# A change to a kernel

A Trainium2 kernel in raw Bass. Each change is traced through the code before it is run; then its result is given, and at the end why.

## The inputs

From the reference program:

~~~python
D_MODEL = 1024
BATCH = 1
SEQ = 256
DEPTH = 2
LRU_WIDTH = D_MODEL // 2
LRU_HEADS = 8
LRU_HEAD_DIM = LRU_WIDTH // LRU_HEADS
CONV_WIDTH = 4
LRU_C = 8.0
RWKV_WIDTH = D_MODEL // 2
RWKV_HEAD_DIM = 64
RWKV_HEADS = RWKV_WIDTH // RWKV_HEAD_DIM
DECAY_LORA = 64
AAA_LORA = 64
GATE_LORA = 128
RWKV_IN = 3 * RWKV_WIDTH + DECAY_LORA + AAA_LORA + GATE_LORA
EVEN_IN = 2 * LRU_WIDTH + RWKV_IN
GN_EPS = 64e-5
DIFF_HEAD_DIM = 64
DIFF_HEADS = D_MODEL // (2 * DIFF_HEAD_DIM)
DIFF_V_DIM = 2 * DIFF_HEAD_DIM
QKV_DIM = 2 * DIFF_HEADS * 2 * DIFF_HEAD_DIM + DIFF_HEADS * DIFF_V_DIM
ROPE_DIM = DIFF_HEAD_DIM // 4
ROPE_THETA = 500000.0
Q_BLOCK = 128
FFN_DIM = 2816
N_EXPERTS = 8
TOP_K = 2
EXPERT_DIM = 3584
RMS_EPS = 1e-6
F32 = jnp.float32
GRID_W = 64
CTX_LEN = 256
QBLK = 128
ROPE_THETA_2 = 10000.0
EPS = 1e-6
POOL_GROUPS = 4
POOL_CH = 64
POOL_DIM = POOL_GROUPS * POOL_CH
POOL_WINDOWS = (2, 4, 8, 16)
HEAD_DIM = 64
GQA_HEADS = 12
GQA_KV_HEADS = 4
MLA_HEADS = 8
MLA_V = 64
def setup_inputs(seed=0):
    out = dict(first_inputs(seed))
    for name, value in second_inputs(seed + 1).items():
        if name != "x":
            out[name + "_2"] = value
    return out
def setup_inputs(seed=0):
    import zlib
    import numpy as np
    out = dict(_drawn_inputs(seed))
    spreads = {}
    factors = {'e_gate_a_b': 8.0,
     'e_gate_x_b': 8.0,
     'e_k_k': 4.963,
     'e_k_a': 2.825,
     'e_gn_w': 3.714,
     'e_gn_b': 3.824,
     'o_k_norm': 3.162,
     'o_lambda_q1': 2.693,
     'o_subln': 3.998,
     'ctx_2': 3.295,
     'l0_ada_b_2': 4.057,
     'l0_norm_mix_2': 5.975,
     'l0_norm_ffn_2': 2.684,
     'l0_pool_scale_2': 5.824,
     'l0_q_gain_2': 8.0,
     'l0_k_gain_2': 8.0,
     'l1_ada_b_2': 4.533,
     'l1_norm_mix_2': 8.0,
     'l1_norm_ffn_2': 2.964,
     'l1_mla_q_a_gain_2': 8.0,
     'l1_mla_kv_a_gain_2': 8.0,
     'l1_mla_w_uq_2': 4.619,
     'l1_mla_q_gain_2': 8.0,
     'l1_mla_k_gain_2': 8.0,
     'l1_na_q_gain_2': 8.0,
     'l1_na_k_gain_2': 8.0,
     'l1_na_rpb_2': 40.765}
    for name, (base, spread) in spreads.items():
        noise = np.random.default_rng([zlib.crc32(name.encode()), seed]).standard_normal(out[name].shape)
        drawn = base * np.exp(spread * noise) if base else spread * noise
        out[name] = jnp.asarray(drawn.astype(out[name].dtype))
    for name, factor in factors.items():
        out[name] = (out[name] * factor).astype(out[name].dtype)
    return out
~~~

## The kernel

This version passes the check below. Parts that the changes do not touch are left out, as marked.

~~~python
import math
import numpy as np
import concourse.bass as bass
from concourse import mybir
from contextlib import ExitStack
P = 128
D = 1024
KD = D // P
T = 256
NT = T // P
F_FFN = 2816
N_EXP = 8
F_EXP = 3584
RING = 4
SLOT = 3 * D
FBLK = 128
NB_FFN = F_FFN // FBLK
NB_EXP = F_EXP // FBLK
# ... lines 19 to 37 left out
FIRST = {}
N_SLOTS = 0
for _name, _n in STREAM:
    FIRST[_name] = N_SLOTS
# ... lines 42 to 48 left out
CAP = P
# ... lines 50 to 75 left out
def program(nc, x_in, ctx_in, pos_in, pack_in, const_in, band_in, bias_in, stream_in, out):
# ... lines 77 to 83 left out
    MUL, ADD, SUB, MAX, MIN = ALU.mult, ALU.add, ALU.subtract, ALU.max, ALU.min
    ctx = ExitStack()
    with ctx:
# ... lines 87 to 97 left out
        with nc.sbuf_tensor("arena", [P, ARENA], f32) as arena:
# ... lines 99 to 101 left out
        r_low = sb("r_low", LOW, f32r)
        sb("arena_between", PARTS0 - LOW)
        r_high = sb("r_high", 29696 - PARTS0, f32r)
        psum = ctx.enter_context(nc.psum_tensor("psum", [P, 8, 512], f32))
        sems = {}
        def sem(name):
            if name not in sems:
                sems[name] = ctx.enter_context(nc.semaphore(name))
            return sems[name]
        w_ready = [sem(f"w_ready{r}") for r in range(RING)]
        w_used = [sem(f"w_used{r}") for r in range(RING)]
        e_ready = [sem(f"expert_ready{r}") for r in range(RING)]
        e_used = [sem(f"expert_used{r}") for r in range(RING)]
        def ar(o, n, spec=None, **kw):
            assert o + n <= ARENA, (o, n, ARENA)
            v = arena[:, o:o + n]
            return v.rearrange(spec, **kw) if spec else v
        def parts(o, n, spec, **kw):
            v = r_low[:, o:o + n] if o < PARTS0 else r_high[:, o - PARTS0:o - PARTS0 + n]
            return v.rearrange(spec, **kw)
# ... lines 122 to 127 left out
        def cst(name):
            o, n = CONST[name]
            return const[:, o:o + n]
        ident = cst("ident")
        slot_of = [ring[:, r * SLOT:(r + 1) * SLOT] for r in range(RING)]
        x_tm = x[:, :].rearrange("p (j d) -> p j d", j=NT)
        xc_tm = xc[:, :].rearrange("p (j d) -> p j d", j=NT)
        mod = [mods[:, 96 * l:96 * l + 96].rearrange("p (c n) -> p c n", n=2) for l in range(2)]
        def ge(layer, which, cond, c):
            o = ((layer * 2 + which) * 2 + cond) * 8 + c
            return geff[:, o:o + 1]
        O_XN, O_HT, O_W = 0, 2048, 6144
        xn = ar(O_XN, 2048, "p (j d) -> p j d", j=NT)
        hT = ar(O_HT, 4096, "p (k t) -> p k t", k=KD)
        counts = {}
        def step(eng, ins, name):
            ins.then_inc(sem(name), 1)
            counts[name] = counts.get(name, 0) + 1
            eng.wait_ge(sem(name), counts[name])
        def slot_ready(pe, n):
            pe.wait_ge(w_ready[n % RING], 16 * (n // RING + 1))
        def slot_used(eng, n):
            eng.wait_ge(w_used[n % RING], n // RING + 1)
# ... lines 151 to 159 left out
        ss, ctx_rstd = sm("ss", 4), sm("ctx_rstd", 2)
# ... lines 161 to 163 left out
        def inverse_root_dve(dve, ssq, width):
            n = ssq.shape[1]
            step(dve, dve.tensor_scalar(mean_sq[:, 0:n], ssq, 1.0 / width, 1e-6, MUL, ADD), "rms_in")
            dve.wait_ge(sem("rms_out"), counts["rms_in"])
            step(dve, dve.reciprocal(inv_rms[:, 0:n], inv_rms[:, 0:n]), "dve_step")
            return inv_rms[:, 0:n]
        def root_act(act, n):
# ... lines 171 to 177 stand in the diff
            rstd = inverse_root_dve(dve, ss[:, 0:NT if rstd_ctx is None else 2 * NT], D)
            if rstd_ctx is not None:
                step(dve, dve.tensor_copy(rstd_ctx, rstd[:, NT:2 * NT]), "dve_step")
            dve.tensor_scalar(xn[:, 0, :], src[:, 0, :], rstd[:, 0:1], None, MUL)
            step(dve, dve.tensor_scalar(xn[:, 1, :], src[:, 1, :], rstd[:, 1:2], None, MUL), "norm_xn")
            if meanwhile:
                meanwhile()
# ... lines 185 to 191 stand in the diff
                    ins.then_inc(sem("norm_half"), 1)
            step(dve, ins, "norm_hT")
        def ctx_squares_dve(dve):
            dve.wait_ge(sem("ctx_in"), 32)
# ... lines 196 to 206 stand in the diff
        O_SPLIT = 11264
        w_hi, w_lo = [parts(O_SPLIT + i * 4 * D, 4 * D, "p (b n) -> p b n", b=2) for i in range(2)]
        d_hi, d_lo = [parts(O_SPLIT + (8 + 4 * i) * D, 4 * D, "p (b n) -> p b n", b=4)
                      for i in range(2)]
        x_hi, x_lo = [parts(o, 2048, "p (k t) -> p k t", k=KD) for o in (0, 27648)]
        def blocks(name, n, bank, o, ready, used, hi, lo):
            def pair(at):
# ... lines 214 to 217 left out
        def place(ph, t0, b0, i, it):
            return (ph + i) % RING, it + (t0 + (ph + i) // RING), it * RING + (b0 + i)
        def turns(nb):
            return (nb - 4) // RING, 2 + (nb - 4) // RING * RING
        def gate_up_pe(pe, f, at, i):
            r, turn, blk = at
# ... lines 224 to 236 left out
        def down_pe(pe, f, at, i, first, last):
            r, turn, blk = at
            s, b, tiles = f["name"], i % 2, f["n"] // P
            pe.wait_ge(sem(s + "_h"), blk + 1)
            pe.wait_ge(f["used"][r], turn + 1)
            for j in range(tiles):
                for hf in range(2):
                    dst = psum[:, f["bank"] - 2 * tiles + 2 * j + hf, :]
                    hi, lo = [d[:, i % 4, hf * 512:(hf + 1) * 512] for d in (d_hi, d_lo)]
                    h_hi, h_lo = f["h_hi"][:, b, j * P:(j + 1) * P], f["h_lo"][:, b, j * P:(j + 1) * P]
                    pe.matmul(dst, h_hi, hi, start=first, stop=False)
                    pe.matmul(dst, h_hi, lo, start=False, stop=False)
                    ins = pe.matmul(dst, h_lo, hi, start=False, stop=last)
            ins.then_inc(sem(s + "_dn"), 1)
# ... lines 251 to 269 left out
        def split_act(act, f, at, i):
            r, turn, blk = at
            act.wait_ge(f["ready"][r], turn * 16 + 16)
            for part in range(2):
                act.activation(w_hi[:, i % 2, part * D:part * D + D], slot_of[r][:, part * D:part * D + D], ACT.Copy)\
                   .then_inc(sem(f["name"] + "_w_hi"), 1)
            if i >= 4 or f.get("ahead"):
                act.wait_ge(sem(f["name"] + "_dn"), blk - 3 + f.get("ahead", 0))
            act.activation(d_hi[:, i % 4, :], slot_of[r][:, 2 * D:3 * D], ACT.Copy).then_inc(sem(f["name"] + "_w_hi"), 1)
        def silu_act(act, f, at, i):
            r, turn, blk = at
            s, b = f["name"], i % 2
            act.wait_ge(sem(s + "_gu"), blk + 1)
            if i >= 2:
                act.wait_ge(sem(s + "_h"), blk - 1)
            act.activation(f["silu"][:, b, :], psum[:, f["bank"] + b, 0:f["n"]], ACT.Silu).then_inc(sem(s + "_silu"), 1)
# ... lines 286 to 300 left out
        def split_dve(dve, f, at, i):
            r, turn, blk = at
            for part in range(3):
                o = part * D
                hi, lo = [w[:, i % 2, o:o + D] if part < 2 else d[:, i % 4, :] for w, d in ((w_hi, d_hi), (w_lo, d_lo))]
                dve.wait_ge(sem(f["name"] + "_w_hi"), blk * 3 + (part + 1))
                ins = dve.tensor_tensor(lo, slot_of[r][:, o:o + D], hi.bitcast(f32), SUB)
                if part == 1:
                    ins.then_inc(sem(f["name"] + "_w_lo"), 1)
            ins.then_inc(f["used"][r], 1)
        def hidden_dve(dve, f, at, i):
            r, turn, blk = at
            s, n, b = f["name"], f["n"], i % 2
            dve.wait_ge(sem(s + "_silu"), blk + 1)
            up = psum[:, f["bank"] + b, n:2 * n]
            dve.tensor_tensor(f["h"][:, b, :], f["silu"][:, b, :], up, MUL)
            dve.tensor_tensor(f["h_hi"][:, b, :], f["silu"][:, b, :], up, MUL).then_inc(sem(s + "_h_hi"), 1)
            dve.wait_ge(sem(s + "_h_hi"), blk + 1)
            dve.tensor_tensor(f["h_lo"][:, b, :], f["h"][:, b, :], f["h_hi"][:, b, :].bitcast(f32), SUB)\
               .then_inc(sem(s + "_h"), 1)
# ... lines 321 to 337 left out
        swiglu = blocks("ffn", T, 4, O_W, w_ready, w_used, x_hi, x_lo)
        def ffn_at(name, q, i):
            return place(FIRST[name] % RING, FIRST[name] // RING, q * NB_FFN, i, 0)
        def ffn_pe(pe, q, name, spread=None):
            n0 = FIRST[name]
            pe.wait_ge(sem("x_lo"), q + 1)
            blocks_pe(pe, swiglu, n0 % RING, n0 // RING, q * NB_FFN, NB_FFN, spread)
        def ffn_act(act, k, q, name):
# ... lines 346 to 354 stand in the diff
            def ahead():
                split_dve(dve, swiglu, ffn_at(name, q, 0), 0)
# ... lines 357 to 369 stand in the diff
        def add_tokens(dve, dst, scale_row=None, tmp=None):
            for j in range(NT):
                src = psum[:, 2 * j:2 * j + 2, :].rearrange("p b n -> p (b n)")
                if scale_row is not None:
# ... lines 374 to 394 stand in the diff
            dve.wait_ge(sem("out_tile"), tiles_out[0])
        def square_sum_dve(dve, src, j):
            step(dve, dve.tensor_tensor_reduce(xn[:, j, :], src[:, j, :], src[:, j, :], 1.0, 0.0, MUL, ADD,
                                               ss[:, j:j + 1]), "dve_step")
        def add_tile_dve(dve, dst, j, src, scale_row=None, tmp=None):
            if scale_row is not None:
                step(dve, dve.tensor_tensor(tmp, src, scale_row, MUL), "dve_step")
                src = tmp
            step(dve, dve.tensor_tensor(dst[:, j, :], dst[:, j, :], src, ADD), "dve_step")
        def out_x_dve(dve, n0, scale_row=None, tmp=None):
            for j in range(NT):
                if j + 1 < NT:
                    out_tile_dve(dve)
                else:
                    slot_used(dve, n0 + 2)
                add_tile_dve(dve, x_tm, j, psum[:, 2 * j:2 * j + 2, :].rearrange("p b n -> p (b n)"), scale_row, tmp)
                square_sum_dve(dve, x_tm, j)
# ... lines 412 to 418 left out
            act.activation(scT, vec("cond", 0, 16), ACT.Silu).then_inc(sem("ada_silu"), 1)
# ... lines 420 to 426 left out
        def ada_pe(pe, l, s0, s1):
# ... lines 428 to 431 left out
            for s in range(s0, s1):
# ... lines 433 to 440 left out
                ins.then_inc(w_used[n % RING], 1)
        def ada_rows_act(act, l, slots=ADA_SLOTS):
            slot_used(act, ada_slot(l, slots - 1))
            act.activation(ada_rows[l], psum[:, 6 + l, 0:COLS], ACT.Copy).then_inc(sem("ada_rows"), 1)
# ... lines 445 to 459 left out
                step(dve, dve.tensor_reduce(dst, parts_ps, AX.X, ADD), "dve_step")
            step(dve, dve.tensor_tensor(mod[l], mod[l], b, ADD), "dve_step")
# ... lines 462 to 466 left out
                    step(dve, dve.scalar_tensor_tensor(geff[:, o:o + 8], sc, 1.0, g, ADD, MUL), "dve_step")
# ... lines 468 to 493 left out
                pe.wait_ge(sem("norm_hT"), 1)
# ... lines 495 to 525 left out
            def S(ins, name="dve_step"):
                step(dve, ins, name)
# ... lines 528 to 556 left out
            def S(ins, name="dve_step"):
                step(dve, ins, name)
# ... lines 559 to 619 left out
            def S(ins, name="dve_step"):
                step(dve, ins, name)
# ... lines 622 to 882 left out
            def S(ins, name="dve_step"):
                step(dve, ins, name)
# ... lines 885 to 912 left out
            def S(ins, name="dve_step"):
                step(dve, ins, name)
# ... lines 915 to 956 left out
            def S(ins, name="dve_step"):
                step(dve, ins, name)
# ... lines 959 to 976 left out
        def split_proj(tag, name, widths, tiles, n, hi, lo, x, x_ready, piece0, done, turn=0, mm0=0):
# ... lines 978 to 994 left out
        def piece_dve(dve, f, i):
            src, hi, lo = piece(f, i)
            dve.wait_ge(sem("piece_hi"), f["piece0"] + i + 1)
            dve.tensor_tensor(lo, src, hi.bitcast(f32), SUB).then_inc(sem("piece_lo"), 1)
        def first_pieces_act(act, f):
            act.wait_ge(sem("ffn_dn"), f["done"])
            for i in range(f["n"]):
                piece_act(act, f, i)
        def first_pieces_dve(dve, f, i0, i1):
            for i in range(i0, i1):
                piece_dve(dve, f, i)
# ... lines 1006 to 1013 left out
                b, tiles = 4 * ((s + f["turn"]) % 2), f["tiles"][s]
# ... lines 1015 to 1024 left out
                    pe.wait_ge(sem("px_lo"), f["x_ready"][s])
# ... lines 1026 to 1029 left out
                    for j in range(f["tiles"][s]):
# ... lines 1031 to 1037 left out
                    ins.then_inc(w_used[(f["n0"] + s) % RING] if half else sem("piece_mm"), 1)
# ... lines 1039 to 1041 left out
            step(dve, dve.tensor_tensor(sq, v, v, MUL), "dve_step")
            step(dve, dve.tensor_reduce(ssq, sq, AX.X, ADD), "dve_step")
            rstd = inverse_root_dve(dve, ssq, width)
            step(dve, dve.tensor_tensor(v, v, rstd.unsqueeze(2).to_broadcast([P, groups, width]), MUL), "dve_step")
            if gain is not None:
                step(dve, dve.tensor_tensor(v, v, gain.unsqueeze(1).to_broadcast([P, groups, width]), MUL), "dve_step")
        def rope_dve(dve, x1, x2, cos, sin, tmp, shape):
            a, b = tmp
            step(dve, dve.tensor_tensor(a, x1, sin, MUL), "dve_step")
            step(dve, dve.tensor_tensor(b, x2, sin, MUL), "dve_step")
            step(dve, dve.tensor_tensor(x1, x1, cos, MUL), "dve_step")
            step(dve, dve.tensor_tensor(x2, x2, cos, MUL), "dve_step")
            step(dve, dve.tensor_tensor(x1, x1, b, SUB), "dve_step")
            step(dve, dve.tensor_tensor(x2, x2, a, ADD), "dve_step")
# ... lines 1056 to 1077 left out
            def S(ins, name="dve_step"):
                step(dve, ins, name)
# ... lines 1080 to 1108 left out
            def S(ins, name="dve_step"):
                step(dve, ins, name)
            for half in range(2):
                ks = slice(4 * half, 4 * half + 4)
                dve.wait_ge(sem("px_hi"), half + 1)
                dve.tensor_tensor(x_lo[:, ks, :], hT[:, ks, 0:T], x_hi[:, ks, :].bitcast(f32), SUB)\
                   .then_inc(sem("px_lo"), 1)
# ... lines 1116 to 1160 left out
            act.wait_ge(sem("norm_tr"), 12)
            for half, ready in ((slice(0, 4), "norm_half"), (slice(4, 8), "norm_hT")):
                act.wait_ge(sem(ready), 3)
                act.activation(x_hi[:, half, :], hT[:, half, 0:T], ACT.Copy).then_inc(sem("px_hi"), 1)
# ... lines 1165 to 1245 left out
        before = ar(8960, P)
# ... lines 1247 to 1277 left out
        def moe_gate_up_pe(pe, at, i, wait_h=True, chunk=None, ctx_part=None):
# ... lines 1279 to 1316 left out
            pe.wait_ge(sem("norm_hT"), 4)
# ... lines 1318 to 1392 left out
        def moe_act(act):
# ... lines 1394 to 1400 left out
            def visit(v, more):
                def at(i, it=0):
                    return place(0, v * G_EXP, v * NB_EXP, i, it)
                def stage(i, it=0, chunk=None, ctx_part=None):
# ... lines 1405 to 1409 left out
                    if chunk is not None:
                        act.wait_ge(sem("moe_gu"), at(i, it)[2] + 1)
                        act.activation(xe[:, chunk, :], psum[:, 6 + i % 2, 3 * P:4 * P], ACT.Copy,
                                       scale=vec("o_ln_ffn", chunk))
# ... lines 1414 to 1444 left out
        def moe_xe_dve(dve, v):
            dve.wait_ge(sem("moe_gather"), 2 * v + 1)
            gain = vec("o_ln_ffn", 0, 4).unsqueeze(2).to_broadcast([P, 4, CAP])
# ... lines 1448 to 1453 left out
        def moe_hidden_dve(dve, at, i):
            r, turn, blk = at
# ... lines 1456 to 1460 left out
        def moe_lo_dve(dve, at, i):
            r, turn, blk = at
# ... lines 1463 to 1467 left out
            def S(ins, name="dve_step"):
                step(dve, ins, name)
# ... lines 1470 to 1518 left out
        def moe_dve(dve):
# ... lines 1520 to 1525 left out
            def visit(v, more):
# ... lines 1527 to 1549 left out
                if more:
                    dve.wait_ge(sem("moe_xe_hi"), v + 2)
                    dve.tensor_tensor(xe_lo, xe, xe_hi.bitcast(f32), SUB).then_inc(sem("moe_xe"), 1)
# ... lines 1553 to 1561 left out
            for j in range(NT):
                dve.wait_ge(sem("moe_sum"), j + 1)
                step(dve, dve.tensor_copy(x_tm[:, j, :], psum[:, 2 * j:2 * j + 2, :].rearrange("p b n -> p (b n)")),
# ... lines 1565 to 1581 stand in the diff
        def attn_slots(n):
            return range(n + 3)
        def attn_pe(pe, units, probs, pT):
# ... lines 1585 to 1597 left out
            def turn(n):
# ... lines 1599 to 1624 left out
        def attn_act(act, units, probs, pT, scale):
            u0 = at_n["act"]
            at_n["act"] += len(units)
            def exps(n):
# ... lines 1629 to 1632 left out
                for i in range(2):
                    ins = act.activation(probs[:, b, i, 0:keys], psum[:, 2 * b + i, 0:keys], ACT.Exp,
                                         bias=at_mx[:, 2 * b + i:2 * b + i + 1], scale=scale,
                                         accum_out=at_rs[:, 2 * b + i:2 * b + i + 1])
                ins.then_inc(sem("at_exp"), 1)
            def turned(n):
# ... lines 1639 to 1642 left out
                act.activation(pT[:, b, :, 0:keys // P, :],
                               psum[:, 4 + 2 * b:6 + 2 * b, 0:keys].rearrange("p i (c q) -> p i c q", q=P),
                               ACT.Copy).then_inc(sem("at_tev"), 1)
# ... lines 1646 to 1660 left out
            def S(ins, name="dve_step"):
                step(dve, ins, name)
# ... lines 1663 to 1677 left out
                if s:
                    normalise(s - 1)
# ... lines 1680 to 1693 stand in the diff
                    (1152, (("l0_k_gain_2", 2),)), (256, (("l0_q_gain_2", 2),)))
        L0_PIECE0 = 2 * N_QKV
        n_l0 = FIRST["l0_in"]
        HALF = KD // 2 * COLS
        l0_hi, l0_lo = [parts(o, 4 * HALF, "p (b n) -> p b n", b=4) for o in (12288, 18432)]
# ... lines 1699 to 1707 left out
        def l0_piece_act(act, i):
# ... lines 1709 to 1713 left out
            act.activation(hi, src, ACT.Copy).then_inc(sem("piece_hi"), 1)
        def l0_piece_dve(dve, i):
            src, hi, lo = l0_piece(i)
            dve.wait_ge(sem("piece_hi"), L0_PIECE0 + i + 1)
            dve.tensor_tensor(lo, src, hi.bitcast(f32), SUB).then_inc(sem("piece_lo"), 1)
        def l0_lo_dve(dve, cond, ks, turn):
            dve.wait_ge(sem("l0_x_hi"), turn)
# ... lines 1721 to 1725 left out
        def l0_units():
            out = []
            for j in range(4):
                keys = 4 * P if j < 2 else 2 * P
                k0 = 4 * P - keys
                for p in range(6):
# ... lines 1732 to 1734 left out
                    out.append({"keys": keys, "bias": None,
                                "q": [gQT[64 * i:64 * i + 64, p, j * P:(j + 1) * P] for i in range(2)],
                                "k": [gKT[64 * i:64 * i + 64, kv[i] // 2, k0:4 * P] for i in range(2)],
# ... lines 1738 to 1744 stand in the diff
            q, cond = L0_UNITS[u]
            pe.wait_ge(sem("l0_x_lo"), 1 if cond else 3)
# ... lines 1747 to 1763 left out
            else:
                ins.then_inc(w_used[l0_slot(q) % RING], 1)
# ... lines 1766 to 1788 left out
        def l0_pe(pe):
# ... lines 1790 to 1812 left out
            pe.wait_ge(sem("q_fm"), 3)
            pe.wait_ge(sem("k_fm"), 2)
# ... lines 1815 to 1825 stand in the diff
            for j in range(NT):
                act.wait_ge(sem("moe_x"), j + 1)
                act.activation(l0_xn[:, j, :], x_tm[:, j, :], ACT.Square, accum_out=ss[:, j:j + 1])\
                   .then_inc(sem("x_squares"), 1)
            root_act(act, NT)
# ... lines 1831 to 1833 left out
            for half, ready in ((slice(0, 4), "norm_half"), (slice(4, 8), "norm_hT")):
                act.wait_ge(sem(ready), 5)
                act.activation(l0_x[0][0][:, half, :], hT[:, half, 0:T], ACT.Copy).then_inc(sem("l0_x_hi"), 1)
# ... lines 1837 to 1853 left out
            act.activation(gQT[:, 1:6, :], psum[:, 1:6, :], ACT.Copy).then_inc(sem("q_fm"), 1)
            act.wait_ge(sem("pool_d"), 2)
            act.activation(dT.rearrange("p m c t -> p m (c t)"), psum[:, 0:2, :], ACT.Copy).then_inc(sem("pool_dev"), 1)
            act.wait_ge(sem("l0_q0"), 1)
            act.activation(gQT[:, 0, :], psum[:, 2, :], ACT.Copy).then_inc(sem("q_fm"), 1)
            attn_act(act, l0_units(), g_probs, g_pT, 0.125)
        def l0_heads_dve(dve, q):
            def S(ins, name="dve_step"):
                step(dve, ins, name)
# ... lines 1863 to 1868 left out
            rstd = inverse_root_dve(dve, hn_ss[:, 0:4 * n], 64).rearrange("p (j g) -> p j g", j=4)
# ... lines 1870 to 1877 left out
            dve.sem_inc(sem("l0_heads"), 1)
        def l0_dve(dve):
            def S(ins, name="dve_step"):
                step(dve, ins, name)
# ... lines 1882 to 1896 left out
            S(dve.tensor_copy(gKT, psum[:, 6:8, :]), "k_fm")
# ... lines 1898 to 1912 stand in the diff
            n = groups * half
# ... lines 1914 to 1916 left out
        fB, fdiag, ftmp = ar(8192, 1024), ar(9216, 1024), ar(10240, 1024)
        def gated_ffn_pe(pe, g, q, name):
            ffn_pe(pe, q, name, lambda: spread_pe(pe, g, fdiag))
        def gated_ffn_dve(dve, g, k, q, layer, cond, dst, name):
            ffn_norm_dve(dve, k, q, name, dst, lambda c: ge(layer, 1, cond, c),
# ... lines 1922 to 1927 stand in the diff
        m_in = ar(6144, 4 * L1_IN, "p (j n) -> p j n", j=4)
# ... lines 1929 to 1938 left out
        m_pT = ar(4096, 2048, "p (u i b q) -> p u i b q", u=2, i=2, b=4)
# ... lines 1940 to 1961 stand in the diff
        def mla_units():
            return [{"keys": 4 * P, "bias": None,
# ... lines 1964 to 1977 left out
        def l1_pe(pe):
# ... lines 1979 to 1999 left out
            ins.then_inc(w_used[n % RING], 1)
# ... lines 2001 to 2009 left out
            ins.then_inc(w_used[n % RING], 1)
# ... lines 2011 to 2039 left out
            spread_pe(pe, 4, l1_diag)
# ... lines 2041 to 2047 stand in the diff
               .then_inc(sem("l1_act"), 1)
            for _ in range(NT):
                root_act(act, 8)
            slot_used(act, FIRST["l1_ukv"])
            act.activation(mkv.rearrange("p j (h n) -> p (j h) n", h=2), psum[:, :, :], ACT.Copy)\
# ... lines 2053 to 2059 left out
            act.activation(mkT[0:96], psum[0:96, :, :], ACT.Copy).then_inc(sem("l1_act"), 1)
# ... lines 2061 to 2063 left out
            act.activation(nkT, psum[:, 2:6, :], ACT.Copy).then_inc(sem("l1_act"), 1)
            attn_act(act, na_units(), m_probs, m_pT, 1.0)
        def l1_dve(dve):
# ... lines 2067 to 2073 stand in the diff
            def heads(at, name, tiles):
                for j in tiles:
                    head_norm_dve(dve, m_in[:, j, at:at + 512].rearrange("p (g d) -> p g d", g=8),
                                  scr.rearrange("p (g d) -> p g d", g=8), 8, 64, mat(name))
            for s in range(len(W_L1) - 1):
# ... lines 2079 to 2085 left out
                elif s == 3:
                    low(C_CKV, 256, 4)
                    dve.sem_inc(sem("l1_dve"), 1)
# ... lines 2089 to 2104 left out
            dve.sem_inc(sem("l1_dve"), 1)
# ... lines 2106 to 2113 left out
            dve.sem_inc(sem("l1_dve"), 1)
# ... lines 2115 to 2123 left out
        def _(sp):
# ... lines 2125 to 2127 left out
            for r in range(RING):
                sp.dma_start(slot_of[r], stream_in[r]).then_inc(w_ready[r], 16)
# ... lines 2130 to 2132 left out
            with sp.Fori(1, min(G_MOE, g_end)) as g:
                for r in range(RING):
                    sp.wait_ge(w_used[r], g)
                    sp.dma_start(slot_of[r], stream_in[g * RING + r]).then_inc(w_ready[r], 16)
            for r in range(RING):
                sp.wait_ge(w_used[r], G_MOE)
                sp.dma_start(slot_of[r], stream_in[MOE_SLOT0 + r]).then_inc(e_ready[r], 16)
            with sp.Fori(1, (N_EXP - 1) * G_EXP) as g:
                for r in range(RING):
                    sp.wait_ge(e_used[r], g)
                    sp.dma_start(slot_of[r], stream_in[g * RING + (MOE_SLOT0 + r)]).then_inc(e_ready[r], 16)
# ... lines 2144 to 2151 left out
            for r in range(RING):
                sp.wait_ge(e_used[r], n_visits * G_EXP)
                sp.dma_start(slot_of[r], stream_in[G_MOE * RING + r]).then_inc(w_ready[r], 16)
            with sp.Fori(G_MOE + 1, g_end) as g:
                for r in range(RING):
                    sp.wait_ge(w_used[r], g)
                    sp.dma_start(slot_of[r], stream_in[g * RING + r]).then_inc(w_ready[r], 16)
# ... lines 2159 to 2162 left out
        def _(pe):
# ... lines 2164 to 2177 left out
            norm_pe(pe, 2)
            diff_pe(pe)
# ... lines 2180 to 2193 stand in the diff
            ada_act(act)
            root_act(act, NT)
            act.wait_ge(sem("lru_dve"), 1)
            act.activation(lexp, lz, ACT.Exp, scale=-1.0).then_inc(sem("lru_act"), 1)
# ... lines 2198 to 2208 left out
            ffn_act(act, 1, 0, "e_ffn")
            first_pieces_act(act, qkv_split)
            root_act(act, NT)
            diff_act(act)
# ... lines 2213 to 2228 stand in the diff
            dve.wait_ge(sem("pack_in"), 32)
            norm_dve(dve, 0, x_tm, lambda c: vec("e_ln_mix", c), None, 0)
# ... lines 2231 to 2249 left out
            norm_dve(dve, 3, x_tm, lambda c: vec("o_ln_ffn", c), None, 0, None, True)
            moe_dve(dve)
# ... lines 2252 to 2265 stand in the diff
    def put(name, a):
        o, n = CONST[name]
# ... lines 2268 to 2288 left out
        src = np.arange(T)[:, None]
# ... lines 2290 to 2321 left out
        at = 0
# ... lines 2323 to 2395 left out
~~~

## The check

Each version is built for the chip and then run in the instruction-level simulator with its race detector on. The run must end, and the outputs must be finite and agree with the reference within bounds. A version can fail by a data race, a semaphore race, a deadlock, NaN or inf, wrong values, a read of memory that it has not written, or a refusal by the build. The simulator fills memory that was never written with NaN and refuses most reads of bytes that still belong to an earlier tile. The race detector takes semaphore waits and drains, with what follows from them, as order. Queue order serves between TensorE's matmuls and transposes, except in the row-tile case below; on another engine it does not order a compute instruction's write after an earlier compute instruction's read, whatever the distance. It also counts as data races, when nothing orders them, two engines on one PSUM bank and 32-partition quadrant, reads included; two matmuls from different row tiles of one tiling mode into one bank and quadrant; and two Pool instructions in which different Q7 cores both read or both write the same 16 partitions, the cores being counted from each operand's start partition. A wait on an engine's compute instruction covers its earlier compute instructions. Most reads of SBUF or PSUM bytes last written under another tensor's name are refused, padding included.

## Change 1, to the kernel above

~~~diff
--- before.py
+++ after.py
@@ -171,7 +171,7 @@
             roots[0] += 1
             act.wait_ge(sem("rms_in"), roots[0])
             act.activation(inv_rms[:, 0:n], mean_sq[:, 0:n], ACT.Sqrt).then_inc(sem("rms_out"), 1)
-        def norm_dve(dve, k, src, gain, shift, off, meanwhile=None, summed=False, xn=xn, rstd_ctx=None):
+        def norm_dve(dve, k, src, gain, shift, off, meanwhile=None, summed=False, xn=xn, rstd_ctx=None, bank=0):
             for j in range(0 if summed else NT):
                 step(dve, dve.tensor_tensor_reduce(xn[:, j, :], src[:, j, :], src[:, j, :], 1.0, 0.0, MUL, ADD,
                                                    ss[:, j:j + 1]), "dve_step")
@@ -185,7 +185,7 @@
             for c in range(KD):
                 if c % 2 == 0:
                     dve.wait_ge(sem("norm_tr"), 4 * k + c // 2 + 1)
-                src_ps = psum[:, c // 2, (c % 2) * T:(c % 2) * T + T]
+                src_ps = psum[:, bank + c // 2, (c % 2) * T:(c % 2) * T + T]
                 ins = dve.tensor_scalar(hT[:, c, off:off + T], src_ps, gain(c), shift(c) if shift else None, MUL,
                                         *([ADD] if shift else []))
                 if c == KD // 2 - 1:
@@ -196,11 +196,11 @@
             for j in range(NT):
                 step(dve, dve.tensor_tensor_reduce(xn[:, j, :], xc_tm[:, j, :], xc_tm[:, j, :], 1.0, 0.0, MUL, ADD,
                                                    ss[:, NT + j:NT + j + 1]), "dve_step")
-        def norm_pe(pe, k, xn=xn):
+        def norm_pe(pe, k, xn=xn, bank=0):
             pe.wait_ge(sem("norm_xn"), k + 1)
             for c in range(KD):
                 for j in range(NT):
-                    ins = pe.transpose(psum[:, c // 2, (c % 2) * T + j * P:(c % 2) * T + j * P + P],
+                    ins = pe.transpose(psum[:, bank + c // 2, (c % 2) * T + j * P:(c % 2) * T + j * P + P],
                                        xn[:, j, c * P:(c + 1) * P], ident)
                 if c % 2:
                     ins.then_inc(sem("norm_tr"), 1)
@@ -346,9 +346,7 @@
             n0 = FIRST[name]
             split_act(act, swiglu, ffn_at(name, q, 0), 0)
             act.wait_ge(sem("norm_tr"), 4 * k + 4)
-            for half, ready in ((slice(0, 4), "norm_half"), (slice(4, 8), "norm_hT")):
-                act.wait_ge(sem(ready), k + 1)
-                act.activation(x_hi[:, half, :], hT[:, half, 0:T], ACT.Copy).then_inc(sem("x_hi"), 1)
+            ffn_x_hi_act(act, swiglu, 0, k + 1)
             split_act(act, swiglu, ffn_at(name, q, 1), 1)
             blocks_act(act, swiglu, n0 % RING, n0 // RING, q * NB_FFN, NB_FFN)
         def ffn_norm_dve(dve, k, q, name, src, gain, shift, also=None, summed=False, rstd_ctx=None):
@@ -357,13 +355,22 @@
                 if also:
                     also()
             norm_dve(dve, k, src, gain, shift, 0, ahead, summed, rstd_ctx=rstd_ctx)
-        def ffn_dve(dve, q, name, spread=None):
-            n0 = FIRST[name]
+        def ffn_x_hi_act(act, f, cond, ready=None):
+            for half in range(2):
+                ks = slice(4 * half, 4 * half + 4)
+                if ready:
+                    act.wait_ge(sem(("norm_half", "norm_hT")[half]), ready)
+                act.activation(f["x_hi"][:, ks, :], hT[:, ks, T * cond:T * cond + T], ACT.Copy).then_inc(sem("x_hi"), 1)
+        def ffn_x_lo_dve(dve, f, q, cond):
             for half in range(2):
                 ks = slice(4 * half, 4 * half + 4)
                 dve.wait_ge(sem("x_hi"), 2 * q + half + 1)
-                ins = dve.tensor_tensor(x_lo[:, ks, :], hT[:, ks, 0:T], x_hi[:, ks, :].bitcast(f32), SUB)
+                ins = dve.tensor_tensor(f["x_lo"][:, ks, :], hT[:, ks, T * cond:T * cond + T],
+                                        f["x_hi"][:, ks, :].bitcast(f32), SUB)
             ins.then_inc(sem("x_lo"), 1)
+        def ffn_dve(dve, q, name, spread=None):
+            n0 = FIRST[name]
+            ffn_x_lo_dve(dve, swiglu, q, 0)
             split_dve(dve, swiglu, ffn_at(name, q, 1), 1)
             blocks_dve(dve, swiglu, n0 % RING, n0 // RING, q * NB_FFN, NB_FFN, spread)
             dve.wait_ge(sem("ffn_dn"), (q + 1) * NB_FFN)
@@ -374,21 +381,23 @@
                     step(dve, dve.tensor_tensor(tmp, src, scale_row, MUL), "dve_step")
                     src = tmp
                 step(dve, dve.tensor_tensor(dst[:, j, :], dst[:, j, :], src, ADD), "dve_step")
+        def out_tile_pe(pe, n0, lhs, j, first, last):
+            for k in range(KD):
+                n = n0 + k // 3
+                if first and k % 3 == 0:
+                    slot_ready(pe, n)
+                w = slot_of[n % RING]
+                for hf in range(2):
+                    o = (k % 3) * D + hf * 512
+                    ins = pe.matmul(psum[:, 2 * j + hf, :], lhs(k)[:, j * P:(j + 1) * P], w[:, o:o + 512],
+                                    start=(k == 0), stop=(k == KD - 1))
+                if last and (k % 3 == 2 or k == KD - 1):
+                    ins.then_inc(w_used[n % RING], 1)
+            if not last:
+                ins.then_inc(sem("out_tile"), 1)
         def out_proj_pe(pe, n0, lhs, tiles):
             for t, j in enumerate(tiles):
-                for k in range(KD):
-                    n = n0 + k // 3
-                    if t == 0 and k % 3 == 0:
-                        slot_ready(pe, n)
-                    w = slot_of[n % RING]
-                    for hf in range(2):
-                        o = (k % 3) * D + hf * 512
-                        ins = pe.matmul(psum[:, 2 * j + hf, :], lhs[:, k, j * P:(j + 1) * P], w[:, o:o + 512],
-                                        start=(k == 0), stop=(k == KD - 1))
-                    if t + 1 == len(tiles) and (k % 3 == 2 or k == KD - 1):
-                        ins.then_inc(w_used[n % RING], 1)
-                if t + 1 < len(tiles):
-                    ins.then_inc(sem("out_tile"), 1)
+                out_tile_pe(pe, n0, lambda k: lhs[:, k, :], j, t == 0, t + 1 == len(tiles))
         tiles_out = [0]
         def out_tile_dve(dve):
             tiles_out[0] += 1
@@ -1565,17 +1574,17 @@
                      "moe_x")
             l0_piece_dve(dve, 1)
             dve.wait_ge(sem("x_squares"), NT)
-        def spread_dve(dve, q, layer, idx, cond, dst, diag):
+        def spread_dve(dve, q, layer, idx, cond, dst, diag, bank=6):
             d3 = diag.rearrange("p (c n) -> p c n", c=8)
             for c in range(8):
                 ins = dve.tensor_scalar(d3[:, c, :], ident, mod[layer][:, 8 * idx + c, cond:cond + 1], None, MUL)
             step(dve, ins, "spread_diag")
             dve.wait_ge(sem("spread_ps"), q + 1)
-            step(dve, dve.tensor_copy(dst, psum[:, 6:8, :].rearrange("p b n -> p (b n)")), "spread_ev")
-        def spread_pe(pe, q, diag):
+            step(dve, dve.tensor_copy(dst, psum[:, bank:bank + 2, :].rearrange("p b n -> p (b n)")), "spread_ev")
+        def spread_pe(pe, q, diag, bank=6):
             pe.wait_ge(sem("spread_diag"), q + 1)
             for b in range(2):
-                ins = pe.matmul(psum[:, 6 + b, :], cst("ones"), diag[:, 512 * b:512 * b + 512], start=True, stop=True)
+                ins = pe.matmul(psum[:, bank + b, :], cst("ones"), diag[:, 512 * b:512 * b + 512], start=True, stop=True)
             ins.then_inc(sem("spread_ps"), 1)
         at_mx, at_rs, at_rc = sm("at_mx", 4), sm("at_rs", 4), sm("at_rc", 4)
         at_n = {"pe": 0, "act": 0, "dve": 0}
@@ -1680,14 +1689,14 @@
         g_in = ar(6144, 6144, "p (j n) -> p j n", j=4)
         gQT = ar(12288, 3072, "p (c t) -> p c t", c=6)
         gKT = ar(2048, 1024, "p (g t) -> p g t", g=2)
-        mixT = ar(16384, 4096, "p (c t) -> p c t", c=8)
+        mixT = [ar(o, 512) for o in (25600, 26112, 26624, 27136, 6144, 6656, 7680, 8192)]
         g_probs = ar(20480, 2048, "p (u i k) -> p u i k", u=2, i=2)
         g_pT = ar(22528, 2048, "p (u i b q) -> p u i b q", u=2, i=2, b=4)
         band = ar(18432, 2048, "p (g i t) -> p g i t", g=4, i=2)
         dT = ar(5120, 1024, "p (m c t) -> p m c t", m=2, c=2)
-        gB = [ar(2048, 1024), ar(3072, 1024)]
-        gdiag = ar(4096, 1024)
-        gtmp = ar(0, 1024)
+        gB = [ar(21504, 1024), ar(13312, 1024)]
+        gdiag = ar(14336, 1024)
+        gtmp = ar(22528, 1024)
         L0_ORDER = (1, 2, 3, 0)
         L0_UNITS = ((0, 1), (1, 1), (0, 0), (1, 0), (2, 1), (2, 0), (3, 1), (3, 0))
         L0_HEADS = ((384, (("l0_q_gain_2", 6),)), (768, (("l0_q_gain_2", 4), ("l0_k_gain_2", 2))),
@@ -1738,7 +1747,7 @@
                                 "v": [[g_in[:, b, 1280 + 64 * kv[i]:1344 + 64 * kv[i]] for b in range(k0 // P, 4)]
                                       for i in range(2)],
                                 "rows": rows,
-                                "o": [(slice(r, r + 64), mixT[r:r + 64, 2 + h // 2, j * P:(j + 1) * P])
+                                "o": [(slice(r, r + 64), mixT[2 + h // 2][r:r + 64, j * P:(j + 1) * P])
                                       for r, h in zip(rows, hs)]})
             return out
         def l0_unit_pe(pe, u):
@@ -1815,11 +1824,18 @@
             pe.wait_ge(sem("pool_yev"), 1)
             attn_pe(pe, l0_units(), g_probs, g_pT)
             pe.wait_ge(sem("at_o"), at_n["pe"])
-            spread_pe(pe, 0, gdiag)
+            n_out = FIRST["l0_out"]
+            def out_tile(j, first=False, last=False):
+                out_tile_pe(pe, n_out, lambda k: mixT[k], j, first, last)
+            out_tile(2, first=True)
+            spread_pe(pe, 0, gdiag, 0)
+            out_tile(3)
+            spread_pe(pe, 1, gdiag, 2)
             pe.wait_ge(sem("spread_ev"), 1)
-            spread_pe(pe, 1, gdiag)
+            out_tile(0)
+            norm_pe(pe, 5, bank=4)
             pe.wait_ge(sem("spread_ev"), 2)
-            out_proj_pe(pe, FIRST["l0_out"], mixT, (2, 3, 0, 1))
+            out_tile(1, last=True)
         def l0_act(act):
             for i in range(2):
                 l0_piece_act(act, i)
@@ -1898,15 +1914,29 @@
             dve.wait_ge(sem("pool_y"), 1)
             for m in range(2):
                 for c in range(2):
-                    S(dve.tensor_scalar(mixT[:, c, m * T:m * T + T], psum[:, 3 + m, c * T:c * T + T],
+                    S(dve.tensor_scalar(mixT[c][:, m * T:m * T + T], psum[:, 3 + m, c * T:c * T + T],
                                         vec("l0_pool_scale_2", c), None, MUL), "pool_yev" if m * c else "dve_step")
             attn_dve(dve, l0_units(), g_probs, 0.125)
-            for cond in range(2):
-                spread_dve(dve, cond, 0, 2, cond, gB[cond], gdiag)
-            for j in range(NT):
+            spread_dve(dve, 0, 0, 2, 1, gB[1], gdiag, 0)
+            def add_ctx(j):
                 out_tile_dve(dve)
                 add_tile_dve(dve, xc_tm, j, psum[:, 4 + 2 * j:6 + 2 * j, :].rearrange("p b n -> p (b n)"), gB[1], gtmp)
-            out_x_dve(dve, FIRST["l0_out"], gB[0], gtmp)
+                square_sum_dve(dve, xc_tm, j)
+            def add_x(j):
+                add_tile_dve(dve, x_tm, j, psum[:, 2 * j:2 * j + 2, :].rearrange("p b n -> p (b n)"), gB[0], gtmp)
+            def ahead():
+                split_dve(dve, swiglu, ffn_at("l0_ffn", 1, 0), 0)
+                out_tile_dve(dve)
+                add_x(0)
+            add_ctx(0)
+            spread_dve(dve, 1, 0, 2, 0, gB[0], gdiag, 2)
+            add_ctx(1)
+            norm_dve(dve, 5, xc_tm, lambda c: ge(0, 1, 1, c), lambda c: mod[0][:, 24 + c, 1:2], T, ahead, True, bank=4)
+            ffn_x_lo_dve(dve, pair[0], 1, 1)
+            split_dve(dve, swiglu, ffn_at("l0_ffn", 1, 1), 1)
+            slot_used(dve, FIRST["l0_out"] + 2)
+            add_x(1)
+            dve.sem_inc(sem("l0_x_sum"), 1)
         def axial_dve(dve, v, groups, width, name, j, half, scratch):
             tab = cst(name)[:, j * 4 * half:(j + 1) * 4 * half].rearrange("p (f a d) -> p f a d", f=2, a=2)
             w = v[:, :, width - 4 * half:width].rearrange("p g (a s d) -> p g a s d", a=2, s=2)
@@ -1922,6 +1952,111 @@
                          lambda c: mod[layer][:, 24 + c, cond:cond + 1], None, cond == 0)
             ffn_dve(dve, q, name, lambda: spread_dve(dve, g, layer, 5, cond, fB, fdiag))
             add_tokens(dve, dst, fB, ftmp)
+        low = parts(2048, 4096, "p (k t) -> p k t", k=KD)
+        pair = (swiglu, dict(swiglu, x_hi=low[:, :, T:2 * T], x_lo=low[:, :, 0:T]))
+        fp_tmp = ar(7168, 1024)
+        N_PAIR = 2 * NB_FFN
+        X_AT, CTX_TURN = 5, NB_FFN + 5
+        ctx_fm = ar(27648, 2048, "p (k t) -> p k t", k=KD)
+        def pair_at(i):
+            n0 = FIRST["l0_ffn"]
+            return place(n0 % RING, n0 // RING, NB_FFN, i, 0)
+        def turn_at(i):
+            for n, at in enumerate((X_AT, CTX_TURN)):
+                if 0 <= i - at < KD:
+                    return n, i - at
+            return None
+        def turned_rows(n, j, c):
+            return xn[:, j, c * P:(c + 1) * P] if n else hT[:, c, T + j * P:T + j * P + P]
+        def pair_pe(pe):
+            pe.wait_ge(sem("x_lo"), 2)
+            for i in range(N_PAIR):
+                half = i // NB_FFN
+                if i == NB_FFN:
+                    pe.wait_ge(sem("x_lo"), 3)
+                gate_up_pe(pe, pair[half], pair_at(i), i)
+                turn = turn_at(i)
+                if turn:
+                    n, c = turn
+                    pe.wait_ge(sem("pair_xn"), n + 1)
+                    if KD * n + c >= 2:
+                        pe.wait_ge(sem("pair_ev"), KD * n + c - 1)
+                    for j in range(NT):
+                        ins = pe.transpose(psum[:, 6 + c % 2, j * P:(j + 1) * P], turned_rows(n, j, c), ident)
+                    ins.then_inc(sem("pair_tr"), 1)
+                if i == NB_FFN + 1:
+                    pe.wait_ge(sem("pair_sum"), 1)
+                if i:
+                    b = (i - 1) % NB_FFN
+                    down_pe(pe, pair[0], pair_at(i - 1), i - 1, b == 0, b == NB_FFN - 1)
+                if i in (1, NB_FFN + 1):
+                    if half:
+                        pe.wait_ge(sem("pair_ev"), KD)
+                    spread_pe(pe, 2 + half, fdiag)
+            down_pe(pe, pair[1], pair_at(N_PAIR - 1), N_PAIR - 1, False, True)
+        def pair_act(act):
+            split_act(act, swiglu, pair_at(0), 0)
+            root_act(act, NT)
+            act.wait_ge(sem("norm_tr"), 24)
+            ffn_x_hi_act(act, pair[0], 1, 6)
+            split_act(act, swiglu, pair_at(1), 1)
+            act.wait_ge(sem("l0_x_sum"), 1)
+            for i in range(N_PAIR):
+                silu_act(act, swiglu, pair_at(i), i)
+                if i + 2 < N_PAIR:
+                    split_act(act, swiglu, pair_at(i + 2), i + 2)
+                if i in (2, NB_FFN + 2):
+                    root_act(act, NT)
+                turn = turn_at(i)
+                if turn:
+                    n, c = turn
+                    act.wait_ge(sem("pair_tr"), KD * n + c + 1)
+                    dst, gain, shift = ((ctx_fm[:, c, :], ge(1, 0, 1, c), mod[1][:, c, 1:2]) if n else
+                                        (hT[:, c, 0:T], ge(0, 1, 0, c), mod[0][:, 24 + c, 0:1]))
+                    act.activation(dst, psum[:, 6 + c % 2, 0:T], ACT.Identity, bias=shift, scale=gain)\
+                       .then_inc(sem("pair_ev"), 1)
+                if i == X_AT + KD:
+                    act.wait_ge(sem("pair_ev"), KD)
+                    ffn_x_hi_act(act, pair[1], 0)
+                if i == CTX_TURN + KD:
+                    act.wait_ge(sem("pair_ev"), 2 * KD)
+                    act.activation(x_hi, ctx_fm, ACT.Copy).then_inc(sem("px_hi"), 1)
+        def pair_rows_dve(dve, n, src):
+            for j in range(NT):
+                if n:
+                    square_sum_dve(dve, src, j)
+                else:
+                    step(dve, dve.tensor_tensor_reduce(hT[:, :, T + j * P:T + j * P + P],
+                                                       src[:, j, :].rearrange("p (k e) -> p k e", k=KD),
+                                                       src[:, j, :].rearrange("p (k e) -> p k e", k=KD), 1.0, 0.0, MUL, ADD,
+                                                       ss[:, j:j + 1]), "dve_step")
+            rstd = inverse_root_dve(dve, ss[:, 0:NT], D)
+            for j in range(NT):
+                dst, rows = ((xn[:, j, :], src[:, j, :]) if n else
+                             (hT[:, :, T + j * P:T + j * P + P], src[:, j, :].rearrange("p (k e) -> p k e", k=KD)))
+                step(dve, dve.tensor_scalar(dst, rows, rstd[:, j:j + 1], None, MUL), "pair_xn" if j else "dve_step")
+        def pair_dve(dve):
+            for i in range(N_PAIR):
+                half = i // NB_FFN
+                hidden_dve(dve, swiglu, pair_at(i), i)
+                if i == NB_FFN:
+                    dve.wait_ge(sem("ffn_dn"), 2 * NB_FFN)
+                    for j in range(NT):
+                        add_tile_dve(dve, xc_tm, j, psum[:, 2 * j:2 * j + 2, :].rearrange("p b n -> p (b n)"), fB, fp_tmp)
+                    dve.sem_inc(sem("pair_sum"), 1)
+                if i + 2 < N_PAIR:
+                    split_dve(dve, swiglu, pair_at(i + 2), i + 2)
+                if i in (1, NB_FFN + 1):
+                    spread_dve(dve, 2 + half, 0, 5, 1 - half, fB, fdiag)
+                if i in (2, NB_FFN + 2):
+                    pair_rows_dve(dve, half, (x_tm, xc_tm)[half])
+                if i == X_AT + KD:
+                    ffn_x_lo_dve(dve, pair[1], 2, 0)
+                if i == CTX_TURN + KD:
+                    dve.wait_ge(sem("px_hi"), 3)
+                    dve.tensor_tensor(x_lo, ctx_fm, x_hi.bitcast(f32), SUB).then_inc(sem("px_lo"), 1)
+            dve.wait_ge(sem("ffn_dn"), 3 * NB_FFN)
+            add_tokens(dve, x_tm, fB, ftmp)
         W_L1 = [COLS] * (L1_IN // COLS) + [L1_IN % COLS]
         TILES_L1 = [2, 2, 4, 4, 4, 4]
         C_CQ, C_NQ, C_CKV, C_KR, C_NK, C_NV = 0, 384, 896, 1152, 1184, 1696
@@ -1940,22 +2075,18 @@
         bias = ar(16768, 4096, "p (j h k) -> p j h k", j=NT, h=8)
         nqT = ar(23936, 1024, "p (c t) -> p c t", c=4)
         nkT = ar(24960, 2048, "p (c t) -> p c t", c=4)
-        lt_hi, lt_lo, lc_lo = [parts(o, 2048, "p (k t) -> p k t", k=KD) for o in (21120, 23168, 25216)]
-        l1_x = ((lt_hi, lt_lo), (x_hi, lc_lo))
+        lt_hi, lt_lo = [parts(o, 2048, "p (k t) -> p k t", k=KD) for o in (21120, 23168)]
+        l1_xn = ar(25216, 2048, "p (j d) -> p j d", j=NT)
+        l1_x = ((lt_hi, lt_lo), (x_hi, x_lo))
         l1_split = split_proj("l1", "l1_in", W_L1, TILES_L1, 2, 14976, 18048,
-                              lambda k, j: [x[:, k, (j % 2) * P:(j % 2) * P + P] for x in l1_x[j // 2]], {0: 3, 1: 4},
+                              lambda k, j: [x[:, k, (j % 2) * P:(j % 2) * P + P] for x in l1_x[j // 2]], {0: 4},
                               2 * N_QKV + 8, 3 * NB_FFN, 1, N_QKV)
-        def l1_x_act(act, cond):
-            act.wait_ge(sem("norm_hT"), 8 + cond)
-            act.activation(l1_x[cond][0], hT[:, :, T * cond:T * cond + T], ACT.Copy).then_inc(sem("px_hi"), 1)
-        def l1_x_dve(dve, cond):
-            dve.wait_ge(sem("px_hi"), 3 + cond)
-            dve.tensor_tensor(l1_x[cond][1], hT[:, :, T * cond:T * cond + T], l1_x[cond][0].bitcast(f32), SUB)\
-               .then_inc(sem("px_lo"), 1)
-        def l1_ahead_dve(dve, cond):
-            piece_dve(dve, l1_split, cond)
-            if cond:
-                l1_x_dve(dve, 0)
+        def l1_x_act(act):
+            act.wait_ge(sem("norm_hT"), 7)
+            act.activation(lt_hi, hT[:, :, 0:T], ACT.Copy).then_inc(sem("px_hi"), 1)
+        def l1_x_dve(dve):
+            dve.wait_ge(sem("px_hi"), 4)
+            dve.tensor_tensor(lt_lo, hT[:, :, 0:T], lt_hi.bitcast(f32), SUB).then_inc(sem("px_lo"), 1)
         l1_diag, l1_B, l1_tmp = ar(0, 1024), ar(27008, 1024), ar(28032, 1024)
         def m_out(p, j):
             return [(slice(0, P), m_mixT[:, p, j * P:(j + 1) * P])]
@@ -2041,7 +2172,6 @@
             pe.wait_ge(sem("spread_ev"), 5)
             out_proj_pe(pe, FIRST["l1_out"], m_mixT, range(NT))
         def l1_act(act):
-            l1_x_act(act, 1)
             split_proj_act(act, l1_split, m_in, {1: [1] * NT, 2: [8] * NT, 3: [1] * 4, 4: [8] * 2, 5: [8] * 2})
             slot_used(act, FIRST["l1_uq"])
             act.activation(mq.rearrange("p j (h n) -> p (j h) n", h=2), psum[:, 4:8, 0:COLS], ACT.Copy)\
@@ -2067,7 +2197,7 @@
             def S(ins, name="dve_step"):
                 step(dve, ins, name)
             scr = m_scr[:, 0:512]
-            l1_x_dve(dve, 1)
+            l1_x_dve(dve)
             def low(at, n, tiles):
                 for j in range(tiles):
                     head_norm_dve(dve, m_in[:, j, at:at + n].unsqueeze(1), scr[:, 0:n].unsqueeze(1), 1, n, None)
@@ -2180,14 +2310,10 @@
             norm_pe(pe, 3)
             moe_pe(pe)
             l0_pe(pe)
-            norm_pe(pe, 5)
-            gated_ffn_pe(pe, 2, 1, "l0_ffn")
-            norm_pe(pe, 6)
-            gated_ffn_pe(pe, 3, 2, "l0_ffn_ctx")
+            pair_pe(pe)
+            norm_pe(pe, 6, l1_xn)
+            l1_pe(pe)
             norm_pe(pe, 7)
-            norm_pe(pe, 8)
-            l1_pe(pe)
-            norm_pe(pe, 9)
             gated_ffn_pe(pe, 5, 3, "l1_ffn")
         @block.scalar
         def _(act):
@@ -2213,16 +2339,13 @@
             root_act(act, NT)
             moe_act(act)
             l0_act(act)
-            for k, q, name in ((5, 1, "l0_ffn"), (6, 2, "l0_ffn_ctx")):
-                root_act(act, NT)
-                ffn_act(act, k, q, name)
+            pair_act(act)
             first_pieces_act(act, l1_split)
             root_act(act, NT)
-            l1_x_act(act, 0)
-            root_act(act, NT)
+            l1_x_act(act)
             l1_act(act)
             root_act(act, NT)
-            ffn_act(act, 9, 3, "l1_ffn")
+            ffn_act(act, 7, 3, "l1_ffn")
         @block.vector
         def _(dve):
             dve.wait_ge(sem("x_in"), 16)
@@ -2252,14 +2375,11 @@
             norm_dve(dve, 4, x_tm, lambda c: ge(0, 0, 0, c), lambda c: mod[0][:, c, 0:1], 0,
                      lambda: [l0_piece_dve(dve, i) for i in (2, 3)], True, l0_xn)
             l0_dve(dve)
-            gated_ffn_dve(dve, 2, 5, 1, 0, 0, x_tm, "l0_ffn")
-            gated_ffn_dve(dve, 3, 6, 2, 0, 1, xc_tm, "l0_ffn_ctx")
-            for k, src, cond in ((7, x_tm, 0), (8, xc_tm, 1)):
-                norm_dve(dve, k, src, lambda c, cond=cond: ge(1, 0, cond, c),
-                         lambda c, cond=cond: mod[1][:, c, cond:cond + 1], T * cond,
-                         lambda cond=cond: l1_ahead_dve(dve, cond))
+            pair_dve(dve)
+            norm_dve(dve, 6, x_tm, lambda c: ge(1, 0, 0, c), lambda c: mod[1][:, c, 0:1], 0,
+                     lambda: first_pieces_dve(dve, l1_split, 0, 2), xn=l1_xn)
             l1_dve(dve)
-            gated_ffn_dve(dve, 5, 9, 3, 1, 0, x_tm, "l1_ffn")
+            gated_ffn_dve(dve, 5, 7, 3, 1, 0, x_tm, "l1_ffn")
             dve.sem_inc(sem("x_final"), 1)
 def constants():
     c = np.zeros((P, N_CONST), np.float32)
~~~

### Trace

1. The diff, hunk by hunk.
- `norm_dve`, `norm_pe`: new `bank`, so the transposes may use banks 4..7.
- `ffn_act`, `ffn_dve`: the x_hi/x_lo splits become helpers taking `f` and `cond` (sems `x_hi`, `x_lo`).
- `out_tile_pe` is cut out of `out_proj_pe` (sems `out_tile`, `w_used`).
- `spread_dve`, `spread_pe`: new `bank`.
- l0 buffers: `mixT` becomes eight 512-column pieces; `gB` moves to 21504 and 13312, `gdiag` to 14336, `gtmp` to 22528.
- `l0_pe`, `l0_dve`: output tiles in the order 2, 3, 0, 1, mixed with spreads and norm 5; new sem `l0_x_sum`.
- New `pair_pe/act/dve` run both l0 FFNs as 44 blocks, with `low`, `fp_tmp`, `ctx_fm` and sems `pair_*`.
- l1: ctx operands become `(x_hi, x_lo)`, `l1_xn` sits at 25216, counts are renumbered.
- The block bodies call the new functions; later norms are 6 and 7.

2. Helpers. For q = 1, `ffn_x_lo_dve` waits `x_hi` at 3 and 4; for q = 2, at 5 and 6. ACT adds two per call, in the order q = 0, 1, 2, 3. `x_lo` reaches 2, 3, then 4 for `ffn_pe(pe, 3, ...)`, which waits `q + 1` = 4. The counts agree.

3. Banks in the new l0 end. `out_tile(2)` fills banks 4,5; spread 0 uses 0,1; `out_tile(3)` uses 6,7; spread 1 uses 2,3. `out_tile(0)` overwrites 0,1 after `spread_ev` 1, `out_tile(1)` overwrites 2,3 after `spread_ev` 2. `norm_pe(pe, 5, bank=4)` waits `norm_xn` 6, which DVE gives after both `add_ctx`. Could `down_pe(0)` overwrite banks 2,3 while `add_x(1)` reads them? It waits `_h` of block 22, and `hidden_dve(0)` follows the stepped `add_x(1)`. The PSUM bank rule in the Trainium skill is met here.

4. `out_tile` counts. Tiles 2, 3 and 0 each increment `out_tile`; DVE takes them in `add_ctx(0)`, `add_ctx(1)` and `ahead`. The last tile increments `w_used` of three slots, and DVE waits `slot_used(dve, FIRST["l0_out"] + 2)`. DVE's wait inside `ahead` needs `out_tile(0)`, which precedes `norm_pe` on PE, so no cycle forms.

5. `mixT` overlay. The pieces at 6144, 6656, 7680 and 8192 lie on columns 0..1023 of `g_in[:,0]` and `g_in[:,1]`. The value columns start at 1280, so row 0's values start at 7424 and row 1's at 8960. Neither is covered. ACT's first silu into 6144 comes after `act.wait_ge(sem("l0_x_sum"), 1)`, which follows the last out-projection matmul. This closes.

6. Lifetimes of the gated-add buffers against the weight split. `w_hi` is `parts(11264, 4096)` with b = 2, so `w_hi[:, 0]` is 11264..13311 and `w_hi[:, 1]` is 13312..15359. Also `d_hi` starts at 19456 with 1024-column pieces, so `gB[1]` (21504) is `d_hi[:, 2]` and `gtmp` (22528) is `d_hi[:, 3]`, touched only by splits 2 and 3. Those splits come after `l0_x_sum`. `gB[0]` is `ar(13312, 1024)`: exactly `w_hi[:, 1, 0:D]`.

7. Is `gB[0]` dead when split 1 writes it? ACT in `pair_act` runs `split_act(act, swiglu, pair_at(1), 1)` and only then `act.wait_ge(sem("l0_x_sum"), 1)`. With i = 1, part 0 writes 13312..14335 through `r_high`. On DVE the order is `norm_dve(5)`, `ffn_x_lo_dve`, `split_dve(dve, swiglu, ffn_at("l0_ffn", 1, 1), 1)`, `slot_used`, `add_x(1)`. `split_dve` at blk = 23 waits `_w_hi` for 23 * 3 + 1 = 70, which is part 0's increment. So DVE has waited for that overwrite to complete before `add_x(1)` executes `step(dve, dve.tensor_tensor(tmp, src, scale_row, MUL), ...)` with `scale_row = gB[0]`.

8. Can the order come out otherwise, or count as a race? The first use, `add_x(0)` in `ahead`, precedes `norm_hT` 6, and ACT waits for that in `ffn_x_hi_act(..., 6)` before split 1; that pair is ordered. The second use is ordered after the overwrite by `_w_hi`. Every schedule therefore reads rounded weights in place of the gate, through `arena`, from bytes last written under `r_high`. That is a read of another tensor's data, which the check refuses; it is no race.

9. The early split 0 on ACT. `split_act(..., pair_at(0), 0)` writes 11264..13311 before `root_act`; formerly `root_act` came first. Could PE still read `g_in[:, 3, 1280:]` at 12032..12287 for its last attention unit? It depends on whether ACT waits for those products at the end of `attn_act`; lines 1646 to 1660 are left out. This stays possible, not shown.

10. The pair loop. The turns run at i = 5..12 and 27..34. Transpose c uses bank 6 + c % 2 and from the third on waits `pair_ev` two behind. The spread at i = 1 is read by DVE before `pair_xn` 1; the one at i = 23 waits `pair_ev` 8 and is read before `pair_xn` 2. ACT runs `root_act` at i = 2 and 24, matching the two `pair_rows_dve` calls. Block 22's down products wait `pair_sum`, after DVE has read banks 0..3. No cycle shows.

11. `low` and `ctx_fm`. x's hi half goes to `low[:, :, T:2*T]` after `pair_ev` 8, when all transposes reading it are done, and lo is formed in place over 0..T. `ctx_fm` shares 27648..29695 with `x_lo`; block 27 runs well after gate/up block 21, the last user of that `x_lo`. `px_hi` 3 orders the in-place subtraction. `LOW` is left out, so whether `r_low` reaches 6144 cannot be shown. The placement of `h_hi`/`h_lo` against `fp_tmp` is also left out.

12. l1. `px_lo` 4 follows 3 on DVE, and `{0: 4}` covers both operands. `l1_xn` spans 25216..27263, clear of `lt_lo` (ending at 25215) and of `x_lo` at 27648. Norms 6 and 7 match waits 7 and 8.

13. Weighing. The certain fault is `add_x(1)` reading `gB[0]` after split 1 has overwritten it as `w_hi[:, 1]`, on every schedule and under a different name. The race of step 9 would be met earlier but rests on unseen lines. If the name check did not stop the read, wrong values would follow. The forecast is a refused read of bytes holding another tensor's data.

Verdict before the run: it reads memory that it has not written, or goes out of bounds (chance of passing: 6 in 100).

### Result

The version passed the check.

## Why change 1 passed

A near version failed with a data race:

~~~text
RaceCondition: Single-core race (core 0)
WRITE(r_low) without proper synchronization with prior op READ(arena) which is PE instruction #11300, but this WRITE is only synchronized with PE instructions through #11299.
Prior Instruction I-6094 :  PE Matmult out=[dt.float32@psum_set+3072:[[4096, 128], [1, 128]]] in=[dt.float32@const_set:[[2376, 128], [1, 128]], dt.float32@arena_set+512:[[29805, 128], [1, 128]]] start_tensor_calc=True stop_tensor_calc=True is_transpose=True tile_size=(128, 128) tile_position=(0, 0) 
[cut]
~~~

From that version to this one:

~~~diff
--- before.py
+++ after.py
@@ -1998,4 +1998,5 @@
             split_act(act, swiglu, pair_at(0), 0)
             root_act(act, NT)
+            act.wait_ge(sem("norm_tr"), 24)
             ffn_x_hi_act(act, pair[0], 1, 6)
             split_act(act, swiglu, pair_at(1), 1)
@@ -2016,6 +2017,8 @@
                        .then_inc(sem("pair_ev"), 1)
                 if i == X_AT + KD:
+                    act.wait_ge(sem("pair_ev"), KD)
                     ffn_x_hi_act(act, pair[1], 0)
                 if i == CTX_TURN + KD:
+                    act.wait_ge(sem("pair_ev"), 2 * KD)
                     act.activation(x_hi, ctx_fm, ACT.Copy).then_inc(sem("px_hi"), 1)
         def pair_rows_dve(dve, n, src):
~~~

The tightest place is the first half of `x_hi`. `x_hi` is `parts(0, 2048)` and `xn` is `ar(0, 2048)`, so writing `x_hi[:, 0:4]` covers columns 0..1023, all of `xn[:, 0]`, which the norm 5 transposes read.

`ffn_x_hi_act(act, pair[0], 1, 6)` waits `norm_half` at 6 for that half. DVE gives this after c = 3, having waited `norm_tr` only to 4 * 5 + 2 = 22. The transposes of c = 4..7 may still be reading `xn`. `act.wait_ge(sem("norm_tr"), 24)` covers them: 4 * 5 + 4 = 24 comes from the last transpose.

The near version lacked that wait. Its message names a `WRITE(r_low)` against PE #11300, a transpose reading `arena_set+512` into `psum_set+3072`. Column 512 is j = 0, c = 4, and PSUM column 3072 is bank 6 = 4 + 4 // 2. Order reached only #11299, likely the last transpose of c = 3. The message, as cut here, does not show the write; the first-half `x_hi` copy is the likely one.

The deciding rule is the check's: a write must be ordered, by waits or drains and what follows from them, after another engine's earlier read of the same bytes. The old `ffn_act` had it as `act.wait_ge(sem("norm_tr"), 4 * k + 4)`.

The feared gate overlay is absent: `gB[0]` is at 21504, written as `d_hi[:, 2]` first by split 2, after `l0_x_sum`.

On a chip. No chip run of this version is shown, and a pass in the simulator leaves that open.

The trace in hindsight. Step 6 went wrong. It exchanged the entries of `gB = [ar(21504, 1024), ar(13312, 1024)]`: `gB[0]` is 21504 and `gB[1]` is 13312. Its "touched only by splits 2 and 3" is also too narrow: `d_hi[:, i % 4, :]` returns to each piece every fourth split, though all of those come after `l0_x_sum`. Steps 7, 8 and 13 rest on that exchange. Split 1 overwrites `gB[1]`, whose last use is `add_ctx(1)`, before norm 5 and so before `norm_hT` 6, which ACT waits for. `add_x(1)` reads 21504, which split 1 does not touch. Reading the list in index order would have shown it.

No step compared `x_hi` with `xn`, both at column 0, or asked what `norm_half` covers. Step 2 only counted `x_hi` and `x_lo`. The printed `if c == KD // 2 - 1:` beside `4 * k + c // 2 + 1` shows that `norm_half` vouches for half the transposes.

Step 9 left a possible second fault in split 0 against the last attention reads. The detector reported none in the passing version; the ordering line is not printed.

To carry over. When a list of buffers is relocated, write each index beside its address before overlaying it. When a half-done signal admits an overwrite, check that every reader of the overwritten columns, not only those behind that half, is waited for.
